# Rebalancing the DVE and ACT work: more norm-turn rounds on ACT, a new spread of the modulation GEMV tiles over the pairs, and an earlier silu of c_2

A Trainium2 kernel in raw Bass, reviewed for correctness before it was run.

## The reference

~~~python
import jax, jax.numpy as jnp
from jax import lax
import numpy as np
import math
D_MODEL = 2048
BATCH = 1
SEQ = 256
DEPTH = 1
ATTN_WIDTH = D_MODEL // 2
HEAD_DIM_ATTN = 128
N_HEADS_ATTN = ATTN_WIDTH // HEAD_DIM_ATTN
DILATION_PATTERNS = ((128, 1), (512, 4), (2048, 16))
RET_WIDTH = D_MODEL // 2
N_HEADS_RET = 4
RET_V_DIM = RET_WIDTH // N_HEADS_RET
RET_QK_DIM = RET_V_DIM // 2
RET_CHUNK = 128
MIX_WIDTH = ATTN_WIDTH + RET_WIDTH
IN_SPLIT_SIZES = (ATTN_WIDTH, ATTN_WIDTH, ATTN_WIDTH, ATTN_WIDTH,
                  N_HEADS_RET * RET_QK_DIM, N_HEADS_RET * RET_QK_DIM, RET_WIDTH, RET_WIDTH)
IN_PROJ_WIDTH = sum(IN_SPLIT_SIZES)
IN_SPLIT_IDX = tuple(int(i) for i in np.cumsum(IN_SPLIT_SIZES)[:-1])
NORM_EPS = 1e-6
MASK_VALUE = -1e30
def rms_norm(x, g):
    xf = x.astype(jnp.float32)
    y = xf * lax.rsqrt(jnp.mean(xf * xf, axis=-1, keepdims=True) + NORM_EPS)
    return (y * g.astype(jnp.float32)).astype(x.dtype)
def alibi_slopes(n_heads):
    return jnp.exp2(-8.0 * (jnp.arange(n_heads, dtype=jnp.float32) + 1.0) / n_heads)
def dilated_window_attention(q, k, v, window, dilation, slopes):
    b, s, h, e = q.shape
    radius = window // (2 * dilation)
    blk = radius
    sub_len = s // dilation
    n_blk = -(-sub_len // blk)
    pad_len = n_blk * blk
    def to_sub(t):
        return t.reshape(b, sub_len, dilation, h, e)
    qs = jnp.pad(to_sub(q), ((0, 0), (0, pad_len - sub_len), (0, 0), (0, 0), (0, 0)))
    qb = qs.reshape(b, n_blk, blk, dilation, h, e)
    def key_windows(t):
        tp = jnp.pad(to_sub(t), ((0, 0), (blk, blk + pad_len - sub_len), (0, 0), (0, 0), (0, 0)))
        tb = tp.reshape(b, n_blk + 2, blk, dilation, h, e)
        return jnp.concatenate([tb[:, :-2], tb[:, 1:-1], tb[:, 2:]], axis=2)
    kw = key_windows(k)
    vw = key_windows(v)
    scores = jnp.einsum('bnirhe,bnjrhe->bnrhij', qb, kw).astype(jnp.float32)
    i_idx = jnp.arange(blk)[:, None]
    j_idx = jnp.arange(3 * blk)[None, :]
    rel = j_idx - blk - i_idx
    key_pos = jnp.arange(n_blk)[:, None] * blk + jnp.arange(3 * blk)[None, :] - blk
    valid = (key_pos >= 0) & (key_pos < sub_len)
    mask = (jnp.abs(rel) <= radius)[None] & valid[:, None, :]
    dist = (jnp.abs(rel) * dilation).astype(jnp.float32)
    bias = -slopes[:, None, None] * dist[None]
    scores = jnp.where(mask[None, :, None, None], scores + bias[None, None, None], MASK_VALUE)
    m = jnp.max(scores, axis=-1, keepdims=True)
    p = jnp.exp(scores - m)
    den = jnp.sum(p, axis=-1)
    o = jnp.einsum('bnrhij,bnjrhe->bnirhe', p, vw.astype(jnp.float32))
    o = o / den.transpose(0, 1, 4, 2, 3)[..., None]
    lse = (m[..., 0] + jnp.log(den)).transpose(0, 1, 4, 2, 3)
    o = o.reshape(b, pad_len, dilation, h, e)[:, :sub_len].reshape(b, s, h, e)
    lse = lse.reshape(b, pad_len, dilation, h)[:, :sub_len].reshape(b, s, h)
    return o, lse
def dilated_attention_mixture(q, k, v):
    slopes = alibi_slopes(q.shape[2])
    outs, lses = [], []
    for window, dilation in DILATION_PATTERNS:
        o, lse = dilated_window_attention(q, k, v, window, dilation, slopes)
        outs.append(o)
        lses.append(lse)
    w = jax.nn.softmax(jnp.stack(lses, axis=0), axis=0)
    o = jnp.sum(w[..., None] * jnp.stack(outs, axis=0), axis=0)
    return o.astype(v.dtype)
def retention_one_direction(q, k, v, log_gamma):
    b, s, h, dk = q.shape
    dv = v.shape[-1]
    c = RET_CHUNK
    n = s // c
    def chunk(t):
        return t.reshape(b, n, c, h, t.shape[-1]).transpose(1, 0, 3, 2, 4)
    qc, kc, vc = chunk(q), chunk(k), chunk(v)
    idx = jnp.arange(c, dtype=jnp.float32)
    rel = idx[:, None] - idx[None, :]
    lg = log_gamma[:, None, None]
    decay = jnp.where(rel[None] >= 0, jnp.exp(jnp.maximum(rel, 0.0)[None] * lg), 0.0).astype(q.dtype)
    xi = jnp.exp((idx[None] + 1.0) * log_gamma[:, None]).astype(q.dtype)[..., None]
    zeta = jnp.exp((c - 1.0 - idx[None]) * log_gamma[:, None]).astype(q.dtype)[..., None]
    g_chunk = jnp.exp(c * log_gamma).astype(q.dtype)[:, None, None]
    def step(state, inp):
        qi, ki, vi = inp
        inner = jnp.einsum('bhid,bhjd->bhij', qi, ki) * decay
        o = jnp.einsum('bhij,bhje->bhie', inner, vi) + jnp.einsum('bhid,bhde->bhie', qi, state) * xi
        state = state * g_chunk + jnp.einsum('bhjd,bhje->bhde', ki * zeta, vi)
        return state, o
    state0 = jnp.zeros((b, h, dk, dv), dtype=q.dtype)
    _, oc = lax.scan(step, state0, (qc, kc, vc))
    return oc.transpose(1, 0, 3, 2, 4).reshape(b, s, h, dv)
def bidirectional_retention(q, k, v, decay_logit_f, decay_logit_b):
    lg_f = jax.nn.log_sigmoid(decay_logit_f.astype(jnp.float32))
    lg_b = jax.nn.log_sigmoid(decay_logit_b.astype(jnp.float32))
    o_f = retention_one_direction(q, k, v, lg_f)
    o_b = jnp.flip(retention_one_direction(jnp.flip(q, 1), jnp.flip(k, 1), jnp.flip(v, 1), lg_b), 1)
    o = (o_f + o_b).astype(jnp.float32)
    o = o * lax.rsqrt(jnp.mean(o * o, axis=-1, keepdims=True) + NORM_EPS)
    return o.astype(v.dtype)
def hybrid_layer(x, c_act, g, w_ada, b_ada, w_in, w_out, dec_f, dec_b):
    b, s, _ = x.shape
    mod = c_act @ w_ada + b_ada
    shift, scale, gate = jnp.split(mod, 3, axis=-1)
    h = rms_norm(x, g) * (1.0 + scale[:, None]) + shift[:, None]
    proj = jnp.einsum('bsd,df->bsf', h, w_in)
    q_a, k_a, v_a, z_a, q_r, k_r, v_r, z_r = jnp.split(proj, IN_SPLIT_IDX, axis=-1)
    q_a = q_a.reshape(b, s, N_HEADS_ATTN, HEAD_DIM_ATTN) * (HEAD_DIM_ATTN ** -0.5)
    k_a = k_a.reshape(b, s, N_HEADS_ATTN, HEAD_DIM_ATTN)
    v_a = v_a.reshape(b, s, N_HEADS_ATTN, HEAD_DIM_ATTN)
    y_a = dilated_attention_mixture(q_a, k_a, v_a).reshape(b, s, ATTN_WIDTH)
    q_r = q_r.reshape(b, s, N_HEADS_RET, RET_QK_DIM)
    k_r = k_r.reshape(b, s, N_HEADS_RET, RET_QK_DIM) * (RET_QK_DIM ** -0.5)
    v_r = v_r.reshape(b, s, N_HEADS_RET, RET_V_DIM)
    y_r = bidirectional_retention(q_r, k_r, v_r, dec_f, dec_b).reshape(b, s, RET_WIDTH)
    y = jnp.concatenate([y_a * jax.nn.silu(z_a), y_r * jax.nn.silu(z_r)], axis=-1)
    out = jnp.einsum('bsf,fd->bsd', y, w_out)
    return x + gate[:, None] * out
def first_inputs(seed: int = 0) -> dict:
    key = jax.random.key(seed)
    ks = jax.random.split(key, 10)
    f32 = jnp.float32
    x = jax.random.normal(ks[0], (BATCH, SEQ, D_MODEL), f32)
    c = jax.random.normal(ks[1], (BATCH, D_MODEL), f32)
    norm_gain = 1.0 + 0.02 * jax.random.normal(ks[2], (DEPTH, D_MODEL), f32)
    w_ada = 0.5 * D_MODEL ** -0.5 * jax.random.normal(ks[3], (DEPTH, D_MODEL, 3 * D_MODEL), f32)
    b_ada = 0.02 * jax.random.normal(ks[4], (DEPTH, 3 * D_MODEL), f32)
    w_in = D_MODEL ** -0.5 * jax.random.normal(ks[5], (DEPTH, D_MODEL, IN_PROJ_WIDTH), f32)
    w_out = MIX_WIDTH ** -0.5 * jax.random.normal(ks[6], (DEPTH, MIX_WIDTH, D_MODEL), f32)
    gamma = 1.0 - jnp.exp2(-5.0 - jnp.arange(N_HEADS_RET, dtype=f32))
    base_logit = jnp.log(gamma) - jnp.log1p(-gamma)
    ret_decay_logit_f = base_logit[None] + 0.1 * jax.random.normal(ks[7], (DEPTH, N_HEADS_RET), f32)
    ret_decay_logit_b = base_logit[None] + 0.1 * jax.random.normal(ks[8], (DEPTH, N_HEADS_RET), f32)
    final_gain = 1.0 + 0.02 * jax.random.normal(ks[9], (D_MODEL,), f32)
    return {"x": x, "c": c, "norm_gain": norm_gain, "w_ada": w_ada, "b_ada": b_ada,
            "w_in": w_in, "w_out": w_out, "ret_decay_logit_f": ret_decay_logit_f,
            "ret_decay_logit_b": ret_decay_logit_b, "final_gain": final_gain}
def first_block(x, c, norm_gain, w_ada, b_ada, w_in, w_out, ret_decay_logit_f, ret_decay_logit_b, final_gain):
    c_act = jax.nn.silu(c)
    h = x
    for layer in range(DEPTH):
        h = hybrid_layer(h, c_act, norm_gain[layer], w_ada[layer], b_ada[layer], w_in[layer],
                         w_out[layer], ret_decay_logit_f[layer], ret_decay_logit_b[layer])
    return rms_norm(h, final_gain)
DEPTH_2 = 2
N_A = DEPTH_2 // 2
N_B = DEPTH_2 - N_A
A_QK_DIM = 128
A_V_DIM = 2 * A_QK_DIM
A_HEADS = D_MODEL // A_V_DIM
A_WIDTH = A_HEADS * A_V_DIM
B_HEAD_DIM = 128
B_HEADS = D_MODEL // B_HEAD_DIM
B_WIDTH = B_HEADS * B_HEAD_DIM
BLOCK = 128
NEG = -1e30
EPS = 1e-5
DN_ALPHA = (2.0 * DEPTH_2) ** 0.25
DN_BETA = (8.0 * DEPTH_2) ** -0.25
def layer_norm(x, g, b):
    xf = x.astype(jnp.float32)
    mu = jnp.mean(xf, axis=-1, keepdims=True)
    var = jnp.mean(jnp.square(xf - mu), axis=-1, keepdims=True)
    y = (xf - mu) * lax.rsqrt(var + EPS)
    return (y * g.astype(jnp.float32) + b.astype(jnp.float32)).astype(x.dtype)
def rms_norm_2(x, g):
    xf = x.astype(jnp.float32)
    y = xf * lax.rsqrt(jnp.mean(jnp.square(xf), axis=-1, keepdims=True) + EPS)
    return (y * g.astype(jnp.float32)).astype(x.dtype)
def to_blocks(a):
    b, s = a.shape[:2]
    a = a.reshape((b, s // BLOCK, BLOCK) + a.shape[2:])
    return jnp.moveaxis(a, 1, 0)
def from_blocks(a):
    a = jnp.moveaxis(a, 0, 1)
    return a.reshape((a.shape[0], a.shape[1] * a.shape[2]) + a.shape[3:])
def alibi_slopes_2(n_heads):
    return jnp.asarray([2.0 ** (-8.0 * (h + 1) / n_heads) for h in range(n_heads)], dtype=jnp.float32)
def diff_attention(h, w_in, w_out, lq1, lk1, lq2, lk2, subln_g, layer_idx):
    B, S, _ = h.shape
    proj = h @ w_in
    q, k, v, g = jnp.split(proj, 4, axis=-1)
    q = q.reshape(B, S, A_HEADS, 2, A_QK_DIM) * (A_QK_DIM ** -0.5)
    k = k.reshape(B, S, A_HEADS, 2, A_QK_DIM)
    v = v.reshape(B, S, A_HEADS, A_V_DIM)
    lam_init = 0.8 - 0.6 * math.exp(-0.3 * layer_idx)
    f32 = jnp.float32
    lam = (jnp.exp(jnp.sum(lq1.astype(f32) * lk1.astype(f32)))
           - jnp.exp(jnp.sum(lq2.astype(f32) * lk2.astype(f32))) + lam_init)
    slopes = alibi_slopes_2(A_HEADS)
    s_pos = jnp.arange(S)
    def block(args):
        qb, i = args
        t_pos = i * BLOCK + jnp.arange(BLOCK)
        dist = (t_pos[:, None] - s_pos[None, :]).astype(f32)
        bias = -slopes[:, None, None] * dist
        sc = jnp.einsum('bqhcd,bkhcd->bhcqk', qb, k).astype(f32) + bias[None, :, None]
        sc = jnp.where(dist >= 0, sc, NEG)
        p = jax.nn.softmax(sc, axis=-1)
        a = p[:, :, 0] - lam * p[:, :, 1]
        return jnp.einsum('bhqk,bkhe->bqhe', a.astype(v.dtype), v)
    o = from_blocks(lax.map(block, (to_blocks(q), jnp.arange(S // BLOCK))))
    o = rms_norm_2(o, subln_g) * (1.0 - lam_init)
    o = o.reshape(B, S, A_WIDTH) * jax.nn.silu(g)
    return o @ w_out
def shared_kv(x, c_act, w_mod_kv, b_mod_kv, w_kv, b_f):
    B, S, _ = x.shape
    mod = c_act @ w_mod_kv + b_mod_kv
    shift, scale = jnp.split(mod, 2, axis=-1)
    hk = x * (1.0 + scale[:, None]) + shift[:, None]
    kvf = hk @ w_kv
    k, v, zf = jnp.split(kvf, [B_WIDTH, 2 * B_WIDTH], axis=-1)
    k = k.reshape(B, S, B_HEADS, B_HEAD_DIM)
    v = v.reshape(B, S, B_HEADS, B_HEAD_DIM)
    log_f = jax.nn.log_sigmoid(zf.astype(jnp.float32) + b_f.astype(jnp.float32))
    F = jnp.cumsum(log_f, axis=1)
    return k, v, F
def forgetting_attention(h, w_q, w_out, k, v, F):
    B, S, _ = h.shape
    f32 = jnp.float32
    proj = h @ w_q
    q, g = jnp.split(proj, 2, axis=-1)
    q = q.reshape(B, S, B_HEADS, B_HEAD_DIM) * (B_HEAD_DIM ** -0.5)
    Fk = jnp.moveaxis(F, 1, 2)
    s_pos = jnp.arange(S)
    def block(args):
        qb, Fq, i = args
        t_pos = i * BLOCK + jnp.arange(BLOCK)
        causal = t_pos[:, None] >= s_pos[None, :]
        decay = jnp.moveaxis(Fq, 1, 2)[..., None] - Fk[:, :, None, :]
        sc = jnp.einsum('bqhd,bkhd->bhqk', qb, k).astype(f32) + decay
        sc = jnp.where(causal, sc, NEG)
        p = jax.nn.softmax(sc, axis=-1)
        return jnp.einsum('bhqk,bkhd->bqhd', p.astype(v.dtype), v)
    o = from_blocks(lax.map(block, (to_blocks(q), to_blocks(F), jnp.arange(S // BLOCK))))
    o = o.reshape(B, S, B_WIDTH) * jax.nn.silu(g)
    return o @ w_out
def second_inputs(seed: int = 0) -> dict:
    key = jax.random.key(seed)
    ks = jax.random.split(key, 20)
    nrm = jax.random.normal
    D = D_MODEL
    x = nrm(ks[0], (BATCH, SEQ, D), jnp.float32)
    c = nrm(ks[1], (BATCH, D), jnp.float32)
    w_mod = nrm(ks[2], (DEPTH_2, D, 3 * D), jnp.float32) * D ** -0.5
    b_mod = nrm(ks[3], (DEPTH_2, 3 * D), jnp.float32) * 0.02
    ln_g = 1.0 + 0.02 * nrm(ks[4], (DEPTH_2, D), jnp.float32)
    ln_b = 0.02 * nrm(ks[5], (DEPTH_2, D), jnp.float32)
    a_w_in = nrm(ks[6], (N_A, D, 4 * A_WIDTH), jnp.float32) * D ** -0.5
    a_w_out = nrm(ks[7], (N_A, A_WIDTH, D), jnp.float32) * (A_WIDTH ** -0.5 * DN_BETA)
    a_lam_q1 = 0.1 * nrm(ks[8], (N_A, A_QK_DIM), jnp.float32)
    a_lam_k1 = 0.1 * nrm(ks[9], (N_A, A_QK_DIM), jnp.float32)
    a_lam_q2 = 0.1 * nrm(ks[10], (N_A, A_QK_DIM), jnp.float32)
    a_lam_k2 = 0.1 * nrm(ks[11], (N_A, A_QK_DIM), jnp.float32)
    a_subln_g = 1.0 + 0.02 * nrm(ks[12], (N_A, A_V_DIM), jnp.float32)
    kv_w_mod = nrm(ks[13], (D, 2 * D), jnp.float32) * D ** -0.5
    kv_b_mod = nrm(ks[14], (2 * D,), jnp.float32) * 0.02
    kv_w = nrm(ks[15], (D, 2 * B_WIDTH + B_HEADS), jnp.float32) * D ** -0.5
    kv_b_f = jax.random.uniform(ks[16], (B_HEADS,), jnp.float32, minval=1.0, maxval=6.0)
    b_w_in = nrm(ks[17], (N_B, D, 2 * B_WIDTH), jnp.float32) * D ** -0.5
    b_w_out = nrm(ks[18], (N_B, B_WIDTH, D), jnp.float32) * (B_WIDTH ** -0.5 * DN_BETA)
    return {"x": x, "c": c, "w_mod": w_mod, "b_mod": b_mod, "ln_g": ln_g, "ln_b": ln_b,
            "a_w_in": a_w_in, "a_w_out": a_w_out, "a_lam_q1": a_lam_q1, "a_lam_k1": a_lam_k1,
            "a_lam_q2": a_lam_q2, "a_lam_k2": a_lam_k2, "a_subln_g": a_subln_g,
            "kv_w_mod": kv_w_mod, "kv_b_mod": kv_b_mod, "kv_w": kv_w, "kv_b_f": kv_b_f,
            "b_w_in": b_w_in, "b_w_out": b_w_out}
def second_block(x, c, w_mod, b_mod, ln_g, ln_b, a_w_in, a_w_out, a_lam_q1, a_lam_k1,
              a_lam_q2, a_lam_k2, a_subln_g, kv_w_mod, kv_b_mod, kv_w, kv_b_f,
              b_w_in, b_w_out):
    c_act = jax.nn.silu(c)
    kv = None
    for l in range(DEPTH_2):
        mod = c_act @ w_mod[l] + b_mod[l]
        shift, scale, gate = jnp.split(mod, 3, axis=-1)
        h = x * (1.0 + scale[:, None]) + shift[:, None]
        if l < N_A:
            y = diff_attention(h, a_w_in[l], a_w_out[l], a_lam_q1[l], a_lam_k1[l],
                               a_lam_q2[l], a_lam_k2[l], a_subln_g[l], l)
        else:
            if kv is None:
                kv = shared_kv(x, c_act, kv_w_mod, kv_b_mod, kv_w, kv_b_f)
            k_sh, v_sh, F_sh = kv
            y = forgetting_attention(h, b_w_in[l - N_A], b_w_out[l - N_A], k_sh, v_sh, F_sh)
        x = layer_norm(DN_ALPHA * x + gate[:, None] * y, ln_g[l], ln_b[l])
    return x
def setup_inputs(seed=0):
    out = dict(first_inputs(seed))
    for name, value in second_inputs(seed + 1).items():
        if name != "x":
            out[name + "_2"] = value
    return out
def reference(
    x, c, norm_gain, w_ada, b_ada, w_in, w_out, ret_decay_logit_f, ret_decay_logit_b,
    final_gain, c_2, w_mod_2, b_mod_2, ln_g_2, ln_b_2, a_w_in_2, a_w_out_2, a_lam_q1_2,
    a_lam_k1_2, a_lam_q2_2, a_lam_k2_2, a_subln_g_2, kv_w_mod_2, kv_b_mod_2, kv_w_2, kv_b_f_2,
    b_w_in_2, b_w_out_2,
):
    x = first_block(
        x, c, norm_gain, w_ada, b_ada, w_in, w_out, ret_decay_logit_f, ret_decay_logit_b,
        final_gain,
    )
    return second_block(
        x, c_2, w_mod_2, b_mod_2, ln_g_2, ln_b_2, a_w_in_2, a_w_out_2, a_lam_q1_2, a_lam_k1_2,
        a_lam_q2_2, a_lam_k2_2, a_subln_g_2, kv_w_mod_2, kv_b_mod_2, kv_w_2, kv_b_f_2, b_w_in_2,
        b_w_out_2,
    )
_drawn_inputs = setup_inputs
def setup_inputs(seed=0):
    import zlib
    import numpy as np
    out = dict(_drawn_inputs(seed))
    spreads = {}
    factors = {'norm_gain': 8.0,
     'b_ada': 3.62,
     'final_gain': 2.694,
     'b_mod_2': 5.839,
     'a_lam_k2_2': 8.0,
     'a_subln_g_2': 8.0,
     'kv_b_mod_2': 8.0}
    for name, (base, spread) in spreads.items():
        noise = np.random.default_rng([zlib.crc32(name.encode()), seed]).standard_normal(out[name].shape)
        drawn = base * np.exp(spread * noise) if base else spread * noise
        out[name] = __import__('jax').numpy.asarray(drawn.astype(out[name].dtype))
    for name, factor in factors.items():
        out[name] = (out[name] * factor).astype(out[name].dtype)
    return out
~~~

## The kernel before

This version passed the check below.

Parts that the change does not touch are left out, as marked.

~~~python
import math
from contextlib import ExitStack
import numpy as np
import concourse.bass as bass
from concourse import mybir
F32 = mybir.dt.float32
F32R = mybir.dt.float32r
ALU = mybir.AluOpType
ACT = mybir.ActivationFunctionType
P = 128
D = 2048
SEQ = 256
TT = SEQ // P
KT = D // P
CHUNK = 512
STEP_KT = 2
STEPS = KT // STEP_KT
SLOTS = 8
LEAD = 4
GEMV_RING = 3
HEAD_RING = 5
TURN_BANKS = 4
TURNS = KT // 2
DIL_HEADS = 8
RET_HEADS = 4
DIFF_HEADS = 8
FOX_HEADS = 16
HEAD = 128
WIDE = 256
QK_SCALE = HEAD ** -0.5
DILATIONS = ((128, 1), (512, 4), (2048, 16))
NEG = -1e30
FLT_MAX = 3e38
NORM_EPS = 1e-6
EPS = 1e-5
LAM_INIT = 0.8 - 0.6 * math.exp(-0.3 * 0)
DN_ALPHA = (2.0 * 2) ** 0.25
(ADA_SHIFT, ADA_SCALE, ADA_GATE, A_SHIFT, A_SCALE, A_GATE, KV_SHIFT, KV_SCALE, B_SHIFT, B_SCALE,
 B_GATE) = range(11)
MODS = 11
PAIRS = 29
PAIR_TILES = {2: 2, 3: 7, 4: 7, 5: 9, 6: 10, 7: 8, 8: 5, 9: 7, 10: 7, 11: 7, 12: 7, 13: 7, 14: 3, 15: 3, 16: 3, 17: 4,
              18: 5, 19: 7, 20: 8, 21: 8, 22: 4, 23: 5, 24: 4, 25: 4, 26: 3}
PAIR_STEPS = 2 * STEPS
STEP_HALVES = ((2, 5, 8, 11, 14, 17, 20, 23, 24, 26, 28, 30, 32, 34, 36),) + 2 * (tuple(range(2, 40, 2)),)
STEP_AT = [{h: s for s, h in enumerate(halves)} for halves in STEP_HALVES]
ATTENTION_PAIR = (4, 14, 24)
GATE_PAIR = (5, 15, 25)
OUT_PAIR = (7, 17, 27)
NORM_PAIR = (8, 18)
TILE_ROUNDS = ((0, 0), (0, 1), (1, 0), (1, 1), (0, 2), (1, 2), (0, 3), (1, 3))
BY_ACT = (1, 3, 5, 7)
BY_DVE = (0, 2, 4, 6)
TURN_PAIR = (0, 7, 9, 17, 19, 23, 27)
FORGET_PAIR = 21
FORGET_COPY, FORGET_TURN, FORGET_SIGMOID = 4, 6, 11
TURN_BEGINS = {6: 1, 16: 3, 22: 5, 26: 6}
TURN_ENDS = {7: 1, 17: 3, 27: 6}
GATED_ROUNDS = 6
TURN_END_AT = 2
NORM_ROW_AT = {(10, 3): (0, 0), (10, 10): (0, 1), (20, 3): (1, 0), (20, 10): (1, 1)}
SQUARES_AT = {(7, 11): 0, (8, 3): 1, (8, 10): 2}
DECAYS_AT, LAMBDA_AT, C_AT = (3, 1), (3, 4), (5, 1)
DECAY_TABLE_AT = {(3, 6): 0, (3, 8): 1, (3, 10): 2, (3, 12): 3}
HALF_KT = KT // 2
SHORT = STEPS // 2
FIRST_PAIR = 2
HEAD_STEPS = 2 * HALF_KT
HEAD_TILES = 2 * KT
FIRST_ORDER = (4, 5, 8, 9, 6, 7)
SECOND_ORDER = (6, 7, 0, 2, 4, 1, 3, 5, 8, 9)
SECOND_AT = HEAD_STEPS + SHORT * len(FIRST_ORDER)
FRONT_STEPS = SECOND_AT + SHORT * len(SECOND_ORDER)
WEIGHT_RUNS = (("w_in", 3072, 2), ("w_in", 6144, 2), ("w_out", 0, 4),
               ("a_w_in_2", 0, 16), ("a_w_out_2", 0, 4), ("kv_w_2", 0, 8), ("b_w_in_2", 0, 8), ("b_w_out_2", 0, 4))
WEIGHT_CHUNKS = sum(n for _, _, n in WEIGHT_RUNS)
VEC_GAIN, VEC_BIAS = 0, KT
VEC_FINAL = VEC_BIAS + MODS * KT
VEC_LN_G, VEC_LN_B = VEC_FINAL + KT, VEC_FINAL + 2 * KT
VECS = VEC_FINAL + 3 * KT
GATES = (ADA_GATE, A_GATE, B_GATE)
def gemv_steps(pair):
    n = PAIR_TILES.get(pair, 0)
    first = HEAD_TILES + sum(k for p, k in PAIR_TILES.items() if p < pair)
    begin, end = {2: (10, 16), 4: (1, 12), 5: (4, 16), 8: (1, 9), 18: (1, 9), 22: (0, 7)}.get(pair, (1, 14))
    return [(begin + i * ((end - begin) / n), first + i) for i in range(n)]
def rounds_at(pair, h):
    if pair in TURN_BEGINS and h >= STEPS:
        m = TURN_BEGINS[pair]
        return [(m, h - STEPS)] if m not in TURN_ENDS.values() or h - STEPS < GATED_ROUNDS else []
    if pair in TURN_ENDS and h == TURN_END_AT:
        return [(TURN_ENDS[pair], r) for r in range(GATED_ROUNDS, TURNS)]
    return []
def rounds_behind(pair, h):
    return rounds_at(*divmod(PAIR_STEPS * pair + h - 1, PAIR_STEPS))
def short_of(n):
    if n < SECOND_AT:
        m, j = divmod(n - HEAD_STEPS, SHORT)
        return FIRST_ORDER[m], 0, m, j
    m, j = divmod(n - SECOND_AT, SHORT)
    return SECOND_ORDER[m], HALF_KT, m, j
def alibi(n):
    return [2.0 ** (-8.0 * (h + 1) / n) for h in range(n)]
def shape_tables():
    t = np.arange(SEQ)
    rel = t[:, None] - t[None, :]
    dist = np.abs(rel).astype(np.float64)
    seen = np.zeros((SEQ, SEQ))
    for window, dilation in DILATIONS:
        seen += (rel % dilation == 0) & (dist <= (window // (2 * dilation)) * dilation)
    log_seen = np.where(seen > 0, np.log(np.maximum(seen, 1)), NEG)
    def by_tile(a):
        return a.reshape(TT, P, SEQ).transpose(1, 0, 2)
    def causal_blocks(a):
        b = by_tile(a)
        return np.concatenate([b[:, 0, :P], b[:, 1, :]], axis=1)
    dil = np.stack([by_tile(np.where(seen > 0, -s * dist + log_seen, NEG)).reshape(P, -1)
                    for s in alibi(DIL_HEADS)])
    diff = np.stack([causal_blocks(np.where(rel >= 0, -s * dist, NEG)) for s in alibi(DIFF_HEADS)])
    causal = causal_blocks(np.where(rel >= 0, 0.0, NEG))
    q_minus_k = t[None, :] - t[:, None]
    fwd = by_tile(np.where(q_minus_k >= 0, q_minus_k, 1e30)).reshape(P, -1)
    bwd = by_tile(np.where(q_minus_k <= 0, -q_minus_k, 1e30)).reshape(P, -1)
    p = np.arange(P)
    neg_upto = -(p[:, None] <= t[None, :]).astype(np.float64)
    out = {"t_ident": np.eye(P), "t_dil": dil, "t_diff": diff, "t_causal": causal, "t_fwd": fwd,
           "t_bwd": bwd, "t_neg_upto": neg_upto}
    return {k: np.ascontiguousarray(v, dtype=np.float32) for k, v in out.items()}
def t_uses(units, has_probs):
    uses = []
    for pair in range(PAIRS):
        for h in range(PAIR_STEPS):
            for layer in range(3):
                at = h + PAIR_STEPS * (pair - ATTENTION_PAIR[layer])
                if at in STEP_AT[layer]:
                    s = STEP_AT[layer][at]
                    if s < units[layer]:
                        uses.append(("qk", layer, s))
                    if has_probs(layer, s - 2):
                        uses.append(("probs", layer, s - 2))
                if pair == OUT_PAIR[layer] and h == 0:
                    uses.append(("end", layer))
        if pair == FORGET_PAIR:
            uses += [("forget_rows",), ("forget",)]
    count = {}
    n = 0
    for u in uses:
        count[u] = n
        n += u[0] != "end"
    return count
def two_blocks(nc, a, out):
    UNITS = [DIL_HEADS + RET_HEADS, 2 * DIFF_HEADS, FOX_HEADS]
    UNIT0 = [0, UNITS[0], UNITS[0] + UNITS[1]]
    SOFT = [DIL_HEADS, UNITS[1], UNITS[2]]
    SOFT0 = [0, SOFT[0], SOFT[0] + SOFT[1]]
    OUTS = [UNITS[0], DIFF_HEADS, FOX_HEADS]
    OUT0 = [0, OUTS[0], OUTS[0] + OUTS[1]]
    def out_of(layer, u):
        if layer == 1:
            return u // 2 if u % 2 else None
        return u
    def is_ret(layer, u):
        return layer == 0 and u >= DIL_HEADS
    def is_normed(layer, u):
        return is_ret(layer, u) or (layer == 1 and u % 2 == 1)
    def has_probs(layer, u):
        return 0 <= u < UNITS[layer] and not is_ret(layer, u) and (layer != 1 or u % 2 == 1)
    T = t_uses(UNITS, has_probs)
    ROOTS = [("x",)]
    for layer in range(3):
        ROOTS += [("head", layer, u) for u in range(UNITS[layer]) if is_normed(layer, u)]
        ROOTS += [("norm", layer, tt) for tt in range(TT)]
    HEAD_ROOTS = {key: n for n, key in enumerate(k for k in ROOTS if k[0] == "head")}
    ROOTS = {key: n for n, key in enumerate(ROOTS)}
    with ExitStack() as ctx:
        def sb(name, shape, dt=F32):
            return ctx.enter_context(nc.sbuf_tensor(name, shape, dt))
        def psum(name, shape):
            return ctx.enter_context(nc.psum_tensor(name, shape, F32))
        def sem(name):
            return ctx.enter_context(nc.semaphore(name))
        resid = sb("resid", [P, TT, D])
        act_hi = sb("act_hi", [P, KT, SEQ], F32R)
        act_lo = sb("act_lo", [P, KT, SEQ], F32R)
        with nc.sbuf_tensor("q_and_k", [P, 2, TT, D], F32), \
                nc.sbuf_tensor("early_hi", [P, LEAD, STEP_KT, CHUNK], F32R) as early_hi:
            pass
        area = sb("area", [P, 3, TT, D])
        Q, K, V = 0, 1, 2
        w_hi = sb("w_hi", [P, LEAD, STEP_KT, CHUNK], F32R)
        with nc.sbuf_tensor("raw", [P, SLOTS, STEP_KT, CHUNK], F32) as raw:
# ... lines 192 to 366 left out
        MOD_SRC = ([(a["t_ada"], D * i) for i in range(3)] + [(a["t_mod0"], D * i) for i in range(3)]
                   + [(a["t_kv_mod"], D * i) for i in range(2)] + [(a["t_mod1"], D * i) for i in range(3)])
        SMALLS, SMALLS_AT = 12, 32
        gate_rows = nc.dram_tensor("gate_rows", (3, D), F32, kind="Internal").ap()
# ... lines 371 to 415 left out
        def _(pool):
# ... lines 417 to 473 left out
            for p in range(FIRST_PAIR, PAIRS):
                loads_after(p)
                if p == max(PAIR_TILES):
                    store_gate(2)
                if p - 1 in OUT_PAIR:
                    inverse_root(("norm", OUT_PAIR.index(p - 1)))
        @block.tensor
        def _(pe):
# ... lines 482 to 575 left out
            def first_rounds(layer):
                pe.wait_ge(t_free, T["end", layer])
                pe.wait_ge(normed, 2 * TT * layer + 1)
                m = TURN_PAIR.index(NORM_PAIR[layer] + 1)
# ... lines 580 to 625 left out
            def turn_rounds(p, h):
                for m, r in rounds_at(p, h):
                    layer = {1: 0, 3: 1, 6: 2}.get(m)
                    if layer is None:
                        if r == 0:
# ... lines 631 to 634 left out
                    if r == 0:
                        pe.wait_ge(t_free, T["end", layer])
                        pe.wait_ge(maxed, 2 * (UNIT0[layer] + UNITS[layer]))
                        pe.wait_ge(finished, OUT0[layer] + OUTS[layer])
# ... lines 639 to 664 left out
            def scores_step(layer, s):
# ... lines 666 to 680 left out
                if 0 <= s - 1 < units:
# ... lines 682 to 690 left out
                    else:
                        for tt, (c0, c1) in enumerate(blocks(layer)):
                            last = nc.tensor.matmul(s_bank[:, c0:c1], q[:, tt * P:(tt + 1) * P], k[:, 0:c1 - c0],
                                                    start=True, stop=(layer != 2))
# ... lines 695 to 703 left out
            def values_step(layer, s):
                units, u0, o0 = UNITS[layer], UNIT0[layer], OUT0[layer]
                if has_probs(layer, s - 2):
# ... lines 707 to 712 left out
                    src = prob_slot(layer, u - 1 if layer == 1 else u)
                    for tt, (c0, c1) in enumerate(blocks(layer)):
                        for j in range((c1 - c0) // P):
                            at = j * SEQ + tt * P if layer == 0 else (tt if j == 0 else 2) * P
# ... lines 717 to 790 left out
        def _(act):
            act.dma_start(resid[:, 0], a["x"][0, 0:P]).then_inc(x_landed[0], 16)
            act.dma_start(ident[:], a["t_ident"]).then_inc(ident_landed, 16)
            def split_high(half, j, landed):
# ... lines 795 to 797 left out
                nc.scalar.copy(w_hi[:, b], raw[:, j % SLOTS]).then_inc(hi_ready, 1)
            def chunk_halves(i, scale, chunk, js):
                for j in js:
                    split_high(i * (STEPS * scale) + (STEPS * chunk + j), j,
                               i * (16 * scale) + 16 * (chunk + 1))
            def decay_powers(n):
                act.wait_ge(decay_ready, 1)
# ... lines 805 to 830 left out
            def tile_round(m, n, i, shift):
                tt, q = TILE_ROUNDS[i]
                layer = n - 1
                if i in BY_ACT:
                    act.wait_ge(turned, TURNS * (m - 1) + i + 1)
                    act_at = BY_ACT.index(i)
                    if act_at >= 3:
                        act.wait_ge(turned_lo, TURNS * (m - 1) + BY_ACT[act_at - 3] + 1)
                    full = spare(act_at)
                    for k in range(4):
# ... lines 841 to 844 left out
                    last.then_inc(tile_shifted_act, 1)
                    act.wait_ge(tile_shifted_act, len(BY_ACT) * layer + BY_ACT.index(i) + 1)
                else:
                    act.wait_ge(tile_shifted, len(BY_DVE) * layer + BY_DVE.index(i) + 1)
                    full = side[:, BY_DVE.index(i) % 2]
                nc.scalar.copy(act_hi[:, 4 * q:4 * q + 4, tt * P:(tt + 1) * P],
                               full.rearrange("p (k t) -> p k t", k=4)).then_inc(turned_hi, 1)
# ... lines 852 to 870 left out
            def pair(i, p0, copy_out, last=False):
                for h in range(PAIR_STEPS):
# ... lines 873 to 881 left out
                    elif not (last and h >= PAIR_STEPS - LEAD):
                        chunk_halves(i, 2, 2 * p0 + (h + LEAD) // STEPS, [(h + LEAD) % STEPS])
                    if step:
                        exp_step(*step)
                        values_step(*step)
                    if static and (p0, h) in SQUARES_AT:
                        square_chunk(SQUARES_AT[p0, h])
                    if static and (p0, h) == C_AT:
                        silu_of_c(2)
                    if static and (p0, h) == (FORGET_PAIR, FORGET_SIGMOID):
# ... lines 892 to 937 left out
            def exp_step(layer, s):
                units, u0, o0 = UNITS[layer], UNIT0[layer], OUT0[layer]
                if 0 <= s - 1 < units and not is_ret(layer, s - 1):
# ... lines 941 to 945 left out
                    elif u >= 4:
                        act.wait_ge(finished, o0 + u - 3)
                    for tt, (c0, c1) in enumerate(blocks(layer)):
                        nc.scalar.activation(p[:, c0:c1], p[:, c0:c1], ACT.Exp, scale=-1.0,
                                             bias=neg_max[:, u % 4, tt:tt + 1],
# ... lines 951 to 1025 left out
            def keep_part(n):
                if n < HEAD_STEPS:
                    chunks = {HEAD_STEPS - 2: (0, 1), HEAD_STEPS - 1: (2, 3)}.get(n, ())
                else:
                    q, _, _, j = short_of(n)
# ... lines 1031 to 1041 left out
            def front():
                for m in range(HEAD_STEPS, FRONT_STEPS + LEAD):
# ... lines 1044 to 1049 left out
                    if step:
                        exp_step(*step)
                        values_step(*step)
                    if at == DECAYS_AT:
                        log_sigmoid(0, 2 * RET_HEADS)
                    if at == LAMBDA_AT:
                        act.wait_ge(lam_products, 2)
                        nc.scalar.activation(lam[:, 2:4], lam[:, 0:2], ACT.Exp).then_inc(lam_exped, 1)
# ... lines 1058 to 1062 left out
                    keep_part(n)
            def keep_at(which, first, scale=1.0, col=0):
                return keep(lambda i, p0, c, tt: area[:, which, tt, bass.ds(
                    i * (2 * CHUNK) + (col + (2 * (p0 - first) + c) * CHUNK), CHUNK)], scale)
            def two_pairs(p0, copy_out):
                with act.Fori(0, 2) as i:
# ... lines 1069 to 1104 left out
        def _(dve):
            chain = [0]
            def link(ins):
                chain[0] += 1
                ins.then_inc(dve_chain, 1)
                dve.wait_ge(dve_chain, chain[0])
            def chunk_halves(i, scale, chunk, js):
                for j in js:
                    dve.wait_ge(hi_ready, i * (STEPS * scale) + (STEPS * chunk + j + 1))
                    nc.vector.tensor_tensor(w_lo[:, j % SLOTS], raw[:, j % SLOTS],
                                            w_hi[:, j % LEAD].bitcast(F32), ALU.subtract).then_inc(lo_ready, 1)
# ... lines 1116 to 1175 left out
            def add_part(n):
# ... lines 1177 to 1180 left out
                for tt in range(TT):
                    dst, bank = part(q, tt), acc_banks[2 * (place % 2) + tt][:]
                    first = part(q, tt)
                    if q in (6, 7):
                        dst = ret_qk[:, tt, q - 6]
                        first, bank = (a.rearrange("p (h e) -> p h e", e=HEAD) for a in (first, bank))
                    nc.vector.scalar_tensor_tensor(out=dst, in0=bank, scalar=part_scale(q), in1=first, op0=ALU.mult,
                                                   op1=ALU.add).then_inc(evacuated, 1)
            def front():
                for m in range(HEAD_STEPS, FRONT_STEPS + LEAD):
# ... lines 1191 to 1209 left out
                    if step:
                        values_step(*step)
                    if (p, h) == DECAYS_AT:
                        log_decays()
                    if (p, h) == LAMBDA_AT:
                        make_lambda()
                        split_forget()
# ... lines 1217 to 1234 left out
            def add_out(layer):
                first = OUT_PAIR[layer]
                alpha = 1.0 if layer == 0 else DN_ALPHA
                def take(i, p0, c):
                    col = i * (2 * CHUNK) + (2 * (p0 - first) + c) * CHUNK
                    dve.wait_ge(half_used, i * 16 + (16 * p0 + STEPS * (c + 1)))
                    dve.wait_ge(gate_landed, 16 * (layer + 1))
# ... lines 1242 to 1251 left out
                    for tt in range(TT):
                        dve.wait_ge(summed, i * 4 + (8 * layer + 4 * (p0 - first) + 2 * c + tt + 1))
                        nc.vector.bn_stats(stats[:, tt, 2 * (p0 - first) + c],
                                           resid[:, tt, bass.ds(col, CHUNK)]).then_inc(measured, 1)
                return take
            def last_out(i, p0, c):
# ... lines 1258 to 1263 left out
                for tt in range(TT):
# ... lines 1265 to 1284 left out
                    dve.wait_ge(root_ready, ROOTS["norm", 2, tt] + 1)
                    for n, x in enumerate(half_row):
                        dve.wait_ge(normed, 4 * TT + 2 * tt + n + 1)
                        nc.vector.scalar_tensor_tensor(out=resid[:, tt, x], in0=resid[:, tt, x],
                                                       scalar=rstd[:, tt:tt + 1], in1=shift[:, x],
                                                       op0=ALU.mult, op1=ALU.add).then_inc(resid_ready, 1)
            def pair(p, take=None, last=False):
                gemv = gemv_steps(p)
                for h in range(PAIR_STEPS):
# ... lines 1294 to 1309 left out
                    elif not (last and h >= PAIR_STEPS - LEAD):
                        chunk_halves(0, 2, 2 * p + (h + LEAD) // STEPS, [(h + LEAD) % STEPS])
                    finish_late(p, h)
                    for at, g in gemv:
# ... lines 1314 to 1319 left out
                    if (p, h) == (FORGET_PAIR, FORGET_COPY):
                        dve.wait_ge(t_ready, T[("forget_rows",)] + 1)
                        for n, used in enumerate((forget_copied, t_free)):
                            cols = slice(n * P, (n + 1) * P)
                            nc.vector.tensor_copy(side[0:FOX_HEADS, 0, cols], t_bank[0:FOX_HEADS, cols]
# ... lines 1325 to 1331 left out
            def scale_turn(n, shift, scale):
                gain = {0: VEC_GAIN, 1: VEC_FINAL, 2: VEC_LN_G}.get(n)
                dve.wait_ge(mod_ready, scale - 1)
                if n == 2:
# ... lines 1336 to 1359 left out
            def turn_rounds(p, h):
                for m, r in rounds_behind(p, h):
                    if m == 5:
                        turn_round(m, 3, r, mod[:, B_SHIFT])
                    else:
                        plain_round(m, r)
            def plain_round(m, r):
                dve.wait_ge(turned_hi, TURNS * (m - 1) + r + 1)
                nc.vector.tensor_tensor(act_lo[:, 2 * r:2 * r + 2],
                                        banks[4 + r % TURN_BANKS][:].rearrange("p (k t) -> p k t", k=2),
                                        act_hi[:, 2 * r:2 * r + 2].bitcast(F32), ALU.subtract).then_inc(turned_lo, 1)
            def square_most():
                dve.wait_ge(chunk_squared, 3 * TT)
                link(nc.vector.tensor_tensor(most_squares[:], chunk_squares[:, :, 0], chunk_squares[:, :, 1], ALU.add))
                link(nc.vector.tensor_tensor(most_squares[:], most_squares[:], chunk_squares[:, :, 2], ALU.add))
                link(nc.vector.tensor_scalar(most_squares[:], most_squares[:], 1.0 / D, NORM_EPS, ALU.mult, ALU.add))
            def norm_tiles(layer, m, n, shift):
                p0 = NORM_PAIR[layer]
                cols = slice(D - CHUNK, D)
                x = resid[:, :, cols]
                steps = PAIR_STEPS * (p0 + 1)
                dve.wait_ge(gate_landed, 16 * (layer + 1))
                def gate_tile(tt):
                    if tt == 0:
                        dve.wait_ge(tile_done, layer + 1)
                    else:
                        dve.wait_ge(half_used, steps)
                    nc.vector.tensor_tensor(side[:, tt], acc_banks[2 + tt][:], area[:, K, 0, cols], ALU.mult
                                            ).then_inc(evacuated, 1)
                def sum_tile(tt):
                    dve.wait_ge(evacuated, 4 * p0 + 2 + tt + 1)
                    nc.vector.scalar_tensor_tensor(out=x[:, tt], in0=x[:, tt], scalar=DN_ALPHA if layer else 1.0,
                                                   in1=side[:, tt], op0=ALU.mult, op1=ALU.add).then_inc(summed, 1)
                def measure_tile(tt):
                    dve.wait_ge(summed, 8 * layer + 6 + tt + 1)
                    if layer == 0:
                        wait(dve, measured, tt)
                        nc.vector.tensor_tensor_reduce(out=probs_t[:, 0], in0=x[:, tt], in1=x[:, tt], scale=1.0,
                                                       scalar=0.0, op0=ALU.mult, op1=ALU.add,
                                                       accum_out=chunk_squares[:, tt, 3:4]).then_inc(measured, 1)
                    else:
                        nc.vector.bn_stats(stats[:, tt, 3], x[:, tt]).then_inc(measured, 1)
                def spread_tile(tt):
                    if layer == 0:
                        dve.wait_ge(measured, tt + 1)
                        nc.vector.scalar_tensor_tensor(out=mean_sq[:, tt:tt + 1], in0=chunk_squares[:, tt, 3:4],
                                                       scalar=1.0 / D, in1=most_squares[:, tt:tt + 1], op0=ALU.mult,
                                                       op1=ALU.add).then_inc(var_ready, 1)
                    else:
                        dve.wait_ge(measured, TT + 6 + tt + 1)
                        link(nc.vector.bn_aggr(moments[:, tt], stats[:, tt]))
                        nc.vector.tensor_scalar(mean_sq[:, tt:tt + 1], moments[:, tt, 1:2], EPS, None, ALU.add
                                                ).then_inc(var_ready, 1)
                def norm_half(tt, n):
                    dve.wait_ge(root_ready, ROOTS["norm", layer, tt] + 1)
                    y, r = resid[:, tt, n * D // 2:(n + 1) * D // 2], rstd[:, tt:tt + 1]
                    if layer == 0:
                        nc.vector.tensor_scalar(y, y, r, None, ALU.mult).then_inc(normed, 1)
                    else:
                        nc.vector.tensor_scalar(y, y, moments[:, tt, 0:1], r, ALU.subtract, ALU.mult
                                                ).then_inc(normed, 1)
                def shift_round(i):
                    dve.wait_ge(turned, TURNS * (m - 1) + i + 1)
                    _, q = TILE_ROUNDS[i]
                    for k in range(4):
                        kt = 4 * q + k
                        last = nc.vector.tensor_scalar(side[:, BY_DVE.index(i) % 2, k * P:(k + 1) * P],
                                                       turn_bank(m, i)[:, k * P:(k + 1) * P], scales[:, n, kt:kt + 1],
                                                       shift[:, kt:kt + 1], ALU.mult, ALU.add)
                    last.then_inc(tile_shifted, 1)
                def low_round(i):
                    tt, q = TILE_ROUNDS[i]
                    dve.wait_ge(turned_hi, TURNS * (m - 1) + i + 1)
                    if i in BY_ACT:
                        full = spare(BY_ACT.index(i))
                    else:
                        full = side[:, BY_DVE.index(i) % 2]
                    tile = (slice(None), slice(4 * q, 4 * q + 4), slice(tt * P, (tt + 1) * P))
                    nc.vector.tensor_tensor(act_lo[tile], full.rearrange("p (k t) -> p k t", k=4),
                                            act_hi[tile].bitcast(F32), ALU.subtract).then_inc(turned_lo, 1)
                def whole_round(i):
                    if i in BY_DVE:
                        shift_round(i)
                    low_round(i)
                gate_tile(0)
                sum_tile(0)
                measure_tile(0)
                spread_tile(0)
                split_early(p0 + 1, LEAD - 1)
                norm_half(0, 0)
                shift_round(0)
                norm_half(0, 1)
                low_round(0)
                gate_tile(1)
                sum_tile(1)
                low_round(1)
                measure_tile(1)
                spread_tile(1)
                norm_half(1, 0)
                shift_round(2)
                norm_half(1, 1)
                low_round(2)
                low_round(3)
                chunk = 2 * p0 + 2
                chunk_halves(0, 2, chunk, (4,))
                shift_round(4)
                low_round(4)
                low_round(5)
                chunk_halves(0, 2, chunk, (5,))
                shift_round(6)
                low_round(6)
                low_round(7)
                chunk_halves(0, 2, chunk, (6, 7))
            def to_norm(layer, m, n, shift):
                def take(i, p0, c):
                    if c == 0:
                        add_out(layer)(i, p0, c)
                    else:
                        norm_tiles(layer, m, n, shift)
                return take
            def norm_row(layer, tt):
                gain, shift = row_places(layer)
                x = resid[:, tt]
                dve.wait_ge(rows_landed, 16 * (1, 3, 5)[layer])
                dve.wait_ge(normed, 2 * (TT * layer + tt + 1))
                if layer == 0:
                    nc.vector.tensor_tensor(x, x, gain, ALU.mult).then_inc(resid_ready, 1)
                else:
                    link(nc.vector.tensor_tensor(x, x, gain, ALU.mult))
                    nc.vector.tensor_tensor(x, x, shift, ALU.add).then_inc(resid_ready, 1)
            def finish_late(p, h):
                step = steps_of(*divmod(PAIR_STEPS * p + h - 1, PAIR_STEPS))
                if step:
                    layer, u = step[0], step[1] - 3
                    if 0 <= u < UNITS[layer] and is_normed(layer, u):
                        finish_normed(layer, u)
            def finish_normed(layer, u):
                c, w = head_cols(layer, u)
                dve.wait_ge(root_ready, ROOTS[("head", layer, u)] + 1)
                for tt in range(TT):
                    o, y, r = o_bank[:, tt * w:(tt + 1) * w], area[:, Q, tt, c:c + w], rstd[:, tt:tt + 1]
                    if layer == 1:
                        last = nc.vector.scalar_tensor_tensor(out=y, in0=o, scalar=r, in1=subln[:], op0=ALU.mult,
                                                              op1=ALU.mult)
                    else:
                        last = nc.vector.tensor_scalar(y, o, r, None, ALU.mult)
                last.then_inc(finished, 1)
            def mix(layer, u):
                if 0 <= u < UNITS[layer] and not is_ret(layer, u):
                    dve.wait_ge(exped, 2 * (SOFT0[layer] + u + 1))
                    if layer != 1:
                        link(nc.vector.reciprocal(rden[:, u % 4], den[:, u % 4]))
                    elif u % 2:
                        p0, p1 = prob_slot(layer, u - 1), prob_slot(layer, u)
                        link(nc.vector.reciprocal(rden[:, u % 4 - 1:u % 4 + 1], den[:, u % 4 - 1:u % 4 + 1]))
                        nc.vector.tensor_scalar(p0[:, 0:P], p0[:, 0:P], rden[:, u % 4 - 1, 0:1], None, ALU.mult)
                        nc.vector.tensor_scalar(p0[:, P:384], p0[:, P:384], rden[:, u % 4 - 1, 1:2], None, ALU.mult)
                        link(nc.vector.tensor_scalar(rden[:, u % 4], rden[:, u % 4], lam[:, 4:5], None, ALU.mult))
                        for tt, (c0, c1) in enumerate(blocks(layer)):
                            last = nc.vector.scalar_tensor_tensor(
                                out=p0[:, c0:c1], in0=p1[:, c0:c1], scalar=rden[:, u % 4, tt:tt + 1],
                                in1=p0[:, c0:c1], op0=ALU.mult, op1=ALU.add)
                        last.then_inc(mixed, 1)
            def values_step(layer, s):
                finish_values(layer, s - 3)
                mix(layer, s - 1)
            def finish_values(layer, u):
                if not 0 <= u < UNITS[layer] or out_of(layer, u) is None or is_normed(layer, u):
                    return
                c, w = head_cols(layer, u)
                dve.wait_ge(weighed, OUT0[layer] + out_of(layer, u) + 1)
                for tt in range(TT):
                    last = nc.vector.tensor_scalar(area[:, Q, tt, c:c + w], o_bank[:, tt * w:(tt + 1) * w],
                                                   rden[:, u % 4, tt:tt + 1], None, ALU.mult)
                last.then_inc(finished, 1)
            def scores_step(layer, s):
                units, u0 = UNITS[layer], UNIT0[layer]
                if 0 <= s - 1 < units:
                    u = s - 1
                    dve.wait_ge(scored, u0 + u + 1)
                    s_bank, p = s_banks[u % 2], prob_slot(layer, u)
                    if layer == 0 and u >= 3:
                        if is_ret(layer, u - 3):
                            dve.wait_ge(weighed, OUT0[layer] + u - 2)
                        else:
                            dve.wait_ge(t_ready, T[("probs", layer, u - 3)] + 1)
                    if layer == 1 and u >= 4:
                        dve.wait_ge(t_ready, T[("probs", layer, (u - 4) | 1)] + 1)
                    if layer == 2 and u >= 4:
                        dve.wait_ge(t_ready, T[("probs", layer, u - 4)] + 1)
                    if is_ret(layer, u):
                        nc.vector.tensor_tensor(p, s_bank[:], decay_table(u - DIL_HEADS), ALU.mult).then_inc(maxed, 2)
                    else:
                        if layer == 0:
                            if u >= 2:
                                dve.wait_ge(bias_landed[u % 2], 16 * (u // 2))
                            else:
                                dve.wait_ge(bias_first, 32)
                            b = bias[:, u % 2]
                        elif layer == 1:
                            h = u // 2
                            dve.wait_ge(bias_landed[h % 2], 16 * (DIL_HEADS // 2 - 1 + h // 2 + 1))
                            b = bias[:, h % 2]
                        else:
                            dve.wait_ge(bias_landed[0], 16 * (DIL_HEADS // 2 - 1 + DIFF_HEADS // 2 + 1))
                            b = bias[:, 0]
                        for tt, (c0, c1) in enumerate(blocks(layer)):
                            nc.vector.tensor_tensor_reduce(
                                out=p[:, c0:c1], in0=s_bank[:, c0:c1], in1=b[:, c0:c1], scale=-1.0, scalar=FLT_MAX,
                                op0=ALU.add, op1=ALU.min, accum_out=neg_max[:, u % 4, tt:tt + 1]).then_inc(maxed, 1)
            def log_sigmoid(n, cols, dst):
                z, nz, e, w, l, d, one = (ls[:, k, 0:cols] for k in range(7))
                nc.vector.scalar_tensor_tensor(out=nz, in0=z, scalar=-1.0, in1=z, op0=ALU.mult,
                                               op1=ALU.min).then_inc(sigmoid_to_act, 1)
                dve.wait_ge(sigmoid_to_dve, 2 * n + 1)
                nc.vector.tensor_scalar(w, e, 1.0, None, ALU.add).then_inc(sigmoid_to_act, 1)
                dve.wait_ge(sigmoid_to_act, 2 * n + 2)
                link(nc.vector.tensor_scalar(d, w, -1.0, None, ALU.add))
# ... lines 1578 to 1639 left out
INPUTS = ["x", "c", "ret_decay_logit_f", "ret_decay_logit_b", "final_gain", "c_2", "ln_g_2", "ln_b_2",
# ... lines 1641 to 1671 left out
def kernel(**inputs):
# ... lines 1673 to 1678 left out
    aps = {name: nc.dram_tensor(f"in_{name}", v.shape, mybir.dt.from_np(v.dtype), kind="ExternalInput").ap()
           for name, v in arrays.items()}
    out = nc.dram_tensor("out_0", (1, SEQ, D), F32, kind="ExternalOutput").ap()
# ... lines 1682 to 1685 left out
~~~

## The change

The change takes load off the Vector engine around the two norm turns. Rounds 4 and 6 of the scale-and-shift move from DVE to ACT, and the low-half splits of the weights are interleaved more finely with the remaining rounds. The 144 GEMV tiles after the head are redistributed over pairs 2 to 26, so that more of them run where DVE has slack. Because tiles 48 and 49 now fall in pair 4, the silu of `c_2` moves to step 9 of that pair, between the last tile that uses `c` and the first that uses `c_2`.

~~~diff
--- before.py
+++ after.py
@@ -38,20 +38,20 @@
 (ADA_SHIFT, ADA_SCALE, ADA_GATE, A_SHIFT, A_SCALE, A_GATE, KV_SHIFT, KV_SCALE, B_SHIFT, B_SCALE,
  B_GATE) = range(11)
 MODS = 11
 PAIRS = 29
-PAIR_TILES = {2: 2, 3: 7, 4: 7, 5: 9, 6: 10, 7: 8, 8: 5, 9: 7, 10: 7, 11: 7, 12: 7, 13: 7, 14: 3, 15: 3, 16: 3, 17: 4,
-              18: 5, 19: 7, 20: 8, 21: 8, 22: 4, 23: 5, 24: 4, 25: 4, 26: 3}
+PAIR_TILES = {2: 3, 3: 9, 4: 6, 5: 8, 6: 9, 7: 8, 8: 5, 9: 8, 10: 8, 11: 8, 12: 8, 13: 8, 14: 4, 15: 4, 16: 3, 17: 5,
+              18: 3, 19: 6, 20: 4, 21: 8, 22: 3, 23: 5, 24: 4, 25: 4, 26: 3}
 PAIR_STEPS = 2 * STEPS
 STEP_HALVES = ((2, 5, 8, 11, 14, 17, 20, 23, 24, 26, 28, 30, 32, 34, 36),) + 2 * (tuple(range(2, 40, 2)),)
 STEP_AT = [{h: s for s, h in enumerate(halves)} for halves in STEP_HALVES]
 ATTENTION_PAIR = (4, 14, 24)
 GATE_PAIR = (5, 15, 25)
 OUT_PAIR = (7, 17, 27)
 NORM_PAIR = (8, 18)
 TILE_ROUNDS = ((0, 0), (0, 1), (1, 0), (1, 1), (0, 2), (1, 2), (0, 3), (1, 3))
-BY_ACT = (1, 3, 5, 7)
-BY_DVE = (0, 2, 4, 6)
+BY_ACT = (1, 3, 4, 5, 6, 7)
+BY_DVE = (0, 2)
 TURN_PAIR = (0, 7, 9, 17, 19, 23, 27)
 FORGET_PAIR = 21
 FORGET_COPY, FORGET_TURN, FORGET_SIGMOID = 4, 6, 11
 TURN_BEGINS = {6: 1, 16: 3, 22: 5, 26: 6}
@@ -59,9 +59,9 @@
 GATED_ROUNDS = 6
 TURN_END_AT = 2
 NORM_ROW_AT = {(10, 3): (0, 0), (10, 10): (0, 1), (20, 3): (1, 0), (20, 10): (1, 1)}
 SQUARES_AT = {(7, 11): 0, (8, 3): 1, (8, 10): 2}
-DECAYS_AT, LAMBDA_AT, C_AT = (3, 1), (3, 4), (5, 1)
+DECAYS_AT, LAMBDA_AT, C_AT = (3, 1), (3, 4), (4, 9)
 DECAY_TABLE_AT = {(3, 6): 0, (3, 8): 1, (3, 10): 2, (3, 12): 3}
 HALF_KT = KT // 2
 SHORT = STEPS // 2
 FIRST_PAIR = 2
@@ -81,9 +81,11 @@
 GATES = (ADA_GATE, A_GATE, B_GATE)
 def gemv_steps(pair):
     n = PAIR_TILES.get(pair, 0)
     first = HEAD_TILES + sum(k for p, k in PAIR_TILES.items() if p < pair)
-    begin, end = {2: (10, 16), 4: (1, 12), 5: (4, 16), 8: (1, 9), 18: (1, 9), 22: (0, 7)}.get(pair, (1, 14))
+    if pair == 4:
+        return [(h, first + i) for i, h in enumerate((0, 1, 3, 4, 12, 14))]
+    begin, end = {2: (9, 16), 3: (0, 16), 5: (0, 15), 8: (1, 9), 18: (1, 9), 22: (0, 7)}.get(pair, (1, 14))
     return [(begin + i * ((end - begin) / n), first + i) for i in range(n)]
 def rounds_at(pair, h):
     if pair in TURN_BEGINS and h >= STEPS:
         m = TURN_BEGINS[pair]
@@ -1461,16 +1463,15 @@
                 low_round(2)
                 low_round(3)
                 chunk = 2 * p0 + 2
                 chunk_halves(0, 2, chunk, (4,))
-                shift_round(4)
                 low_round(4)
                 low_round(5)
                 chunk_halves(0, 2, chunk, (5,))
-                shift_round(6)
                 low_round(6)
+                chunk_halves(0, 2, chunk, (6,))
                 low_round(7)
-                chunk_halves(0, 2, chunk, (6, 7))
+                chunk_halves(0, 2, chunk, (7,))
             def to_norm(layer, m, n, shift):
                 def take(i, p0, c):
                     if c == 0:
                         add_out(layer)(i, p0, c)
~~~

## The check

The check is the build for the chip, then a run in the instruction-level simulator with its race detector on. The run must end, and the outputs must be finite and agree with the reference within bounds. The ways it can end:

A. it passes
B. a data race: two accesses to the same memory (SBUF, PSUM or DRAM) that nothing orders, a PSUM bank conflict among them
C. a semaphore race: a wait that different increments can meet, or an increment or clear that is not ordered with a wait and can change what the wait sees
D. deadlock or hang: instructions wait on each other for ever, whether the build finds the cycle, the simulator stops, or the run times out
E. NaN or inf turns up in an output or on the way
F. wrong values: finite, but they differ from the reference by more than the check allows
G. a read of memory that was never written or still holds another tile's data, or an access out of bounds
H. the build refuses the kernel: no space, an operand or instruction that the hardware rules do not allow, or a check of the builder such as low-precision accumulation
I. the chip stops the program with an error

## The review, before the run

**Tile totals and deadlines.** The new `PAIR_TILES` sums to 144, and with `HEAD_TILES` = 32 that is 176 = 11·16. The running count is 44 after pair 3, 50 after 4, 80 after 8, 128 after 15, 160 after 22 and 176 after 26. A_SHIFT and A_SCALE (tiles below 80) are still done in pair 8. KV (below 128) and A_GATE (below 96) finish earlier than before. B_SCALE (below 160) finishes in pair 22, at step 4 instead of 5. `scale_turn`'s `mod_ready` waits stay satisfiable.

**Norm turn, spare slots.** ACT's reuse wait is `BY_ACT[act_at - 3] + 1`, which fits three slots; `spare` is not shown, but the old fourth use already wrapped.
- Rounds 1, 3 and 4 take slots 0, 1 and 2. Rounds 5, 6 and 7 take them again.
- The reuse waits are `turned_lo` at base+2, base+4 and base+5, which are low rounds 1, 3 and 4.
- DVE issues the low rounds in order 0 to 7, so each count means the right round.
- Each low round first waits for `turned_hi`, so ACT's own read of the slot is covered too.

**Counts.** ACT's `tile_shifted_act` waits use `len(BY_ACT) * layer`, giving 6 and then 12. `tile_shifted` gets two increments per layer against `len(BY_DVE) * layer`. Both match. `side` now holds only rounds 0 and 2, so its reuse by rounds 4 and 6 disappears.

**PSUM.** Rounds 4 and 6 are now read by ACT. Low round 7 waits for `turned_hi` at base+8, so a later bank user that waits for all low rounds is ordered behind those reads. PE's bank-release lines are not shown.

**Lock order in the turn.** Round 7 on ACT now needs low round 4, which stands behind `chunk_halves(..., (4,))` on DVE. In the old order `shift_round(4)` stood there too, so ACT already had to split step 4 before its round 4. Split 6 now stands before low round 7, and PE step 2 uses kt 4 and 5 from rounds 1 and 3. No cycle appears.

**Silu of c_2: least trust.** `C_AT` becomes `(4, 9)`. The one visible test of it is in ACT's `pair`: `if static and (p0, h) == C_AT: silu_of_c(2)`. Which pairs run through that function?
- `HEAD_STEPS` = 16, `SECOND_AT` = 16 + 4·6 = 40 and `FRONT_STEPS` = 40 + 4·10 = 80.
- With `PAIR_STEPS` = 16, the front covers steps up to 79, so all of pair 4 (64 to 79) belongs to `front()`.
- `WEIGHT_CHUNKS` = 48 is 24 pairs, exactly pairs 5 to 28, and those are the pairs left for `pair`.

The old `(5, 1)` was therefore the second step of the first ordinary pair, and `pair` met it. `(4, 9)` lies in the front. There ACT is seen testing `DECAYS_AT` and `LAMBDA_AT`. Five lines after them are unseen; the decay tables of pair 3 must sit there, and nothing shows a `C_AT` test. The change adds none.

If the front has no such test, `silu_of_c(2)` is never issued. Tile 48 is the first tile of `t_mod0` and needs silu(`c_2`). DVE reaches it at pair 4, step 12. ACT produces that vector and DVE consumes it, so the passing version must order the two by a semaphore. DVE would wait on an increment that never comes. ACT, PE and the ring loads then stop behind DVE. Were that ordering only implicit, the GEMV would use the wrong vector, giving wrong values or a race with the load of `c_2`.

A smaller doubt is whether the load of `c_2` is issued early enough for step 9 with a ring of three. That code is not shown, and it would fail the same way.

**Numerics.** An affine step on ACT instead of DVE changes only rounding, and rounds 5 and 7 already ran that way.

Chances: A 0.22, B 0.04, C 0.02, D 0.62, E 0.01, F 0.06, G 0.02, H 0.01, I 0.00.

Forecast: D

## The result

The version deadlocked.

~~~text
DeadlockException: Deadlock detected!
simulate(): machine quiescent with 17 timeline(s) still parked — deadlock:
  core 0 I-10513: parked on SemWait { wait: SyncWait { sync_type: semaphore, id: 162, ant_name: Some("silu_ready"), wait_mode: sem_ge_imm, wait_value: Some(2), wait_reg: None }, receive_overhead_ns: 11 }
  core 0 I-12586: parked on SemWait { wait: SyncWait { sync_type: semaphore, id: 127, ant_name: Some("half_used"), wait_mode: sem_ge_reg, wait_value: None, wait_reg: Some("SP_tmp_253") }, receive_overhead_ns: 0 }
  core 0 I-1965: parked on DeviceAcquire { device: Engine { engine: PE, component: WAIT_STAGE }, role: OTHER, parts: DeviceParts { mask: 65535, mode: 0 } }
  core 0 I-1965: parked on SemWait { wait: SyncWait { sync_type: semaphore, id: 147, ant_name: Some("t_free"), wait_mode: sem_ge_imm, wait_value: Some(8), wait_reg: None }, receive_overhead_ns: 29 }
  core 0 I-1966: parked on DeviceAcquire { device: Engine { engine: PE, component: WAIT_STAGE }, role: OTHER, parts: DeviceParts { mask: 65535, mode: 0 } }
  core 0 I-1967: parked on DeviceAcquire { device: Engine { engine: PE, component: WAIT_STAGE }, role: OTHER, parts: DeviceParts { mask: 65535, mode: 0 } }
  core 0 I-1968: parked on DeviceAcquire { device: Engine { engine: PE, component: WAIT_STAGE }, role: OTHER, parts: DeviceParts { mask: 65535, mode: 0 } }
  core 0 I-1970: parked on DeviceAcquire { device: Engine { engine: PE, component: WAIT_STAGE }, role: OTHER, parts: DeviceParts { mask: 65535, mode: 0 } }
  core 0 I-446: parked on SemWait { wait: SyncWait { sync_type: semaphore, id: 145, ant_name: Some("gemv_used"), wait_mode: sem_ge_imm, wait_value: Some(49), wait_reg: None }, receive_overhead_ns: 8 }
  core 0 I-8061: parked on DeviceAcquire { device: Engine { engine: Activation, component: WAIT_STAGE }, role: OTHER, parts: DeviceParts { mask: 65535, mode: 0 } }
  core 0 I-8061: parked on SemWait { wait: SyncWait { sync_type: semaphore, id: 153, ant_name: Some("maxed"), wait_mode: sem_ge_imm, wait_value: Some(8), wait_reg: None }, receive_overhead_ns: 8 }
  core 0 I-8062: parked on DeviceAcquire { device: Engine { engine: Activation, component: WAIT_STAGE }, role: OTHER, parts: DeviceParts { mask: 65535, mode: 0 } }
  core 0 I-8063: parked on DeviceAcquire { device: Engine { engine: Activation, component: WAIT_STAGE }, role: OTHER, parts: DeviceParts { mask: 65535, mode: 0 } }
  The program has branches, so an instruction said to be still to come may never run.
[cut]
~~~

## The repair

A later version passed the same check. Against the failing version:

~~~diff
--- before.py
+++ after.py
@@ -882,20 +882,18 @@
                     elif static and p0 - 1 in NORM_PAIR and h < LEAD:
                         pass
                     elif not (last and h >= PAIR_STEPS - LEAD):
                         chunk_halves(i, 2, 2 * p0 + (h + LEAD) // STEPS, [(h + LEAD) % STEPS])
                     if step:
                         exp_step(*step)
                         values_step(*step)
                     if static and (p0, h) in SQUARES_AT:
                         square_chunk(SQUARES_AT[p0, h])
-                    if static and (p0, h) == C_AT:
-                        silu_of_c(2)
                     if static and (p0, h) == (FORGET_PAIR, FORGET_SIGMOID):
                         log_sigmoid(1, TT * FOX_HEADS)
                     if static:
                         turn_rounds(p0, h)
                     if copy_out and j == STEPS - 1:
                         act.wait_ge(half_used, i * 16 + (16 * p0 + h + 1))
                         copy_out(i, p0, c)
             def turn_rounds(p, h):
                 for m, r in rounds_at(p, h):
@@ -1051,18 +1049,20 @@
                     head_step(m)
                     if step:
                         exp_step(*step)
                         values_step(*step)
                     if at == DECAYS_AT:
                         log_sigmoid(0, 2 * RET_HEADS)
                     if at == LAMBDA_AT:
                         act.wait_ge(lam_products, 2)
                         nc.scalar.activation(lam[:, 2:4], lam[:, 0:2], ACT.Exp).then_inc(lam_exped, 1)
+                    if at == C_AT:
+                        silu_of_c(2)
                     if at in DECAY_TABLE_AT:
                         decay_powers(DECAY_TABLE_AT[at])
                     kt, late = divmod(m - HEAD_STEPS - 3, 3)
                     if late == 0 and 0 <= kt < HALF_KT:
                         head_kt(HALF_KT + kt)
                     keep_part(n)
             def keep_at(which, first, scale=1.0, col=0):
                 return keep(lambda i, p0, c, tt: area[:, which, tt, bass.ds(
                     i * (2 * CHUNK) + (col + (2 * (p0 - first) + c) * CHUNK), CHUNK)], scale)
~~~

## Which parts matter

Each of these was run through the same check:

- only the part of the repair at lines 891 to 892 (from `if static and (p0, h) == C_AT:`) of the failing version: deadlocked, as before
- only the part of the repair at lines 1060 to 1060 (from `if at in DECAY_TABLE_AT:`) of the failing version: passed the check

## Why

**The fault.** The change moves `C_AT` from `(5, 1)` to `(4, 9)`. On ACT the only test of it in the printed lines stood inside `pair`: `if static and (p0, h) == C_AT:` followed by `silu_of_c(2)`. That function never runs with `p0` equal to 4.

- `HEAD_STEPS` is 16, `SECOND_AT` is 40 and `FRONT_STEPS` is 40 + 4·10 = 80. With `PAIR_STEPS` = 16, pair 4 covers steps 64 to 79, so it belongs to `front()`.
- `WEIGHT_CHUNKS` is 48, or 24 pairs, which are exactly pairs 5 to 28.
- The old `(5, 1)` was the second step of the first ordinary pair. The new place lies in `front()`, which had no `C_AT` test.

So `silu_of_c(2)` is never issued. This is a missing producer, not two engines in the wrong order.

**How the message comes about.** The tiles before pair 4 number 32 + 3 + 9 = 44. Pair 4 therefore holds tiles 44 to 49, at steps 0, 1, 3, 4, 12 and 14. Tile 48 is the first tile of `t_mod0`, which needs silu of `c_2`. Its step, 12, comes after step 9, where the activation was meant to be.

In the old version 48 tiles were done after pair 4. Tile 48 began at step 4 of pair 5, after `(5, 1)`.

The other parked waits fit a stop at tile 48:

- `silu_ready` at 2 is the wait for the second silu. The printed message does not name its engine. DVE is inferred, because progress of `maxed` stops with it.
- `gemv_used` at 49, taking one increment per tile (the lines that raise it are left out), asks for tile 48 to be finished. With `GEMV_RING` = 3, that is what a load of tile 51 would wait for.
- `maxed` at 8 is ACT waiting for unit 3 of layer 0, since each unit adds 2. DVE writes unit 3 in `scores_step` with `s` = 4, which `STEP_HALVES` puts at step 14 of pair 4. DVE did not get that far.
- `t_free` at 8 on PE and `half_used` on SP are consistent with engines queued behind these two. The lines that raise `t_free` at this point of the program are left out.

In code order, ACT's parked place at step 14 lies after step 9. ACT was therefore not kept from the activation by its own wait: it had already passed the place where the activation should have been. DVE's stop at step 12 comes before its work for step 14. ACT waits on DVE, and DVE waits on an increment that no engine's program contains.

**The repair.** The line that cures it is the new test in ACT's `front()`: `if at == C_AT:` with `silu_of_c(2)`. That part alone passed the check. It supplies the missing increment and the missing data, so it is a cure and does not merely silence the check.

Deleting the old test in `pair` has nothing to do with the failure. That part alone deadlocked as before. The deleted lines were dead once `C_AT` named a step of pair 4, and leaving them in cannot issue the activation twice.

The other changes are not at fault either: the new `BY_ACT` and `BY_DVE`, the tile counts, the step lists of `gemv_steps` and the reordered turn all stand in the version that passed.

**Not settled.** The body of `silu_of_c`, the DVE lines that wait on `silu_ready`, and the part of the message that was cut are not shown. Restoring `(5, 1)` would not help, since tile 48 now comes before it; not run.

## On a chip

It would hang on a chip as well, because the increment is absent from the instruction streams and no timing can supply it. The Trainium skill's page "Debugging Trainium Hangs" lists an unsatisfiable set of semaphore waits as a cause of kernel-level hangs; this program was not run on a chip.

## The review in hindsight

The forecast was right, and the message confirms the mechanism. The deciding step was the question "Which pairs run through that function?", answered by arithmetic: 80 front steps take in all of pair 4, and 48 chunks leave pairs 5 to 28 for `pair`.

The review also put the stop at tile 48, "pair 4, step 12". That agrees with the parked `gemv_used` wait at 49 and the `maxed` wait at 8. It kept the unseen lines of `front()` as the open point, which was fair, since a `C_AT` test could have stood there. The repair's context lines show that none of the five unseen lines did, and the run of the one repair part shows that the call was missing.

Its smaller doubt, whether `c_2` is loaded early enough for step 9, is closed by the passing run of the one repair part. No real flaw appears in the parts that these runs test.

## What to carry to other kernels

When a schedule constant such as `C_AT` is moved, find every place that compares against it, and work out which range of steps each of those functions actually covers. A test that never comes true drops its instructions without a word, and the first sign may be a consumer waiting for an increment that is in no program. In such a deadlock, look for the wait whose producer is missing. Here the parked waits on `maxed` and `gemv_used` only told how far the stopped engine had come.
